# A change to a kernel

A Trainium2 kernel in raw Bass. Each change is traced through the code before it is run; then its result is given, and at the end why.

## The inputs

From the reference program:

~~~python
D_MODEL = 1024
BATCH = 1
SEQ = 512
DEPTH = 1
N_MIXERS = 2
N_HYENA_LAYERS = (DEPTH + N_MIXERS - 1) // N_MIXERS
N_NA_LAYERS = DEPTH // N_MIXERS
GRID_W = 64
RMS_EPS = 1e-6
HY_SHORT_CONV = 3
HY_EMB_DIM = 33
HY_N_BANDS = (HY_EMB_DIM - 1) // 2
HY_FILTER_WIDTH = 64
HY_FAST_DECAY_PCT = 0.3
HY_SLOW_DECAY_PCT = 1.5
HY_DECAY_TARGET = 1e-2
NA_HEADS = 16
NA_HEAD_DIM = D_MODEL // NA_HEADS
NA_KH = 8
NA_KW = 16
FFN_HIDDEN = -(-8 * D_MODEL // (3 * 256)) * 256
DEPTH_2 = 2
CHUNK = 64
N_MEM = 256
A_GROUPS = 4
A_GROUP_DIM = 128
A_WIDTH = A_GROUPS * A_GROUP_DIM
A_BLOCK = 128
FOX_HEADS = 8
FOX_HEAD_DIM = 64
FOX_WIDTH = FOX_HEADS * FOX_HEAD_DIM
Q_BLOCK = 128
POOL_WINDOWS = (2, 4, 8, 16)
POOL_GROUP_DIM = 128
POOL_WIDTH = len(POOL_WINDOWS) * POOL_GROUP_DIM
CONV_WIDTH = 512
CONV_K = 3
MIX_WIDTH = 1024
EVEN_IN = 2 * A_WIDTH + 3 * FOX_WIDTH + FOX_HEADS
ODD_IN = POOL_WIDTH + 3 * CONV_WIDTH
XA_HEADS = 4
XA_HEAD_DIM = 128
XA_WIDTH = XA_HEADS * XA_HEAD_DIM
def setup_inputs(seed=0):
    out = dict(first_inputs(seed))
    for name, value in second_inputs(seed + 1).items():
        if name != "x":
            out[name + "_2"] = value
    return out
def setup_inputs(seed=0):
    import zlib
    import numpy as np
    out = dict(_drawn_inputs(seed))
    spreads = {}
    factors = {'norm_ffn': 2.74,
     'hy_f_b1': 8.0,
     'hy_f_b2': 8.0,
     'hy_f_b3': 8.0,
     'hy_f_freq': 8.0,
     'g_xa_2': 8.0,
     'g_mem_2': 5.503,
     'xa_gq_2': 8.0,
     'xa_gk_2': 8.0,
     'e_g_qn_2': 6.017,
     'e_g_kn_2': 5.236,
     'o_s_pool_2': 2.932}
    for name, (base, spread) in spreads.items():
        noise = np.random.default_rng([zlib.crc32(name.encode()), seed]).standard_normal(out[name].shape)
        drawn = base * np.exp(spread * noise) if base else spread * noise
        out[name] = __import__('jax').numpy.asarray(drawn.astype(out[name].dtype))
    for name, factor in factors.items():
        out[name] = (out[name] * factor).astype(out[name].dtype)
    return out
~~~

## The kernel

This version passes the check below. Parts that the changes do not touch are left out, as marked.

~~~python
import math
from contextlib import ExitStack, contextmanager
import numpy as np
import concourse.bass as bass
from concourse import mybir
P = 128
T = 512
D = 1024
KT = D // P
TT = T // P
FF = -(-(8 * D) // (3 * 256)) * 256
FT = FF // P
# ... lines 13 to 18 left out
HEADS, HD = 8, 64
XH, XD = 4, 128
CH = 64
MIXED_AT = 58 * 1024
TWO_PI = (6.28125, 1.9340515136718750e-3, 1.2556659146e-6)
PI_BELOW = 3.1415925
NF = 2 * T
HALF = D // 2
# ... lines 27 to 31 left out
def param_columns():
    col, at = {}, 0
# ... lines 34 to 81 left out
def fox_vector_steps():
# ... lines 83 to 89 left out
    for p in range(PAIRS):
        for qt in range(TT):
            if p + 1 < PAIRS:
                scores(p + 1, qt)
            elif waiting:
                order.append(waiting.pop())
# ... lines 96 to 100 left out
class Count:
    def __init__(self, sem, step=1):
        self.sem, self.step, self.n, self.i, self.per = sem, step, 0, None, 0
    def value(self, back=0):
        v = self.step * (self.n - back)
        return v if self.i is None else self.i * (self.step * self.per) + v
    def next(self, k=1):
        self.n += k
        return self.value()
# ... lines 110 to 119 left out
def build(nc, ins, out):
# ... lines 121 to 127 left out
    def at(name, shape, dtype=F32, offset=None):
        size = 4 * int(np.prod(shape[1:]))
        if offset is None:
            offset = base[0]
            base[0] = -(-(offset + size) // 32) * 32
        assert offset + size <= END, name
        return nc.alloc_sbuf_tensor_at(name, list(shape), dtype, offset=offset)
# ... lines 135 to 141 left out
    x_at = base[0]
# ... lines 143 to 160 left out
    def par(name, k=0, rows=P):
        return param[0:rows, COL[name] + k:COL[name] + k + 1]
# ... lines 163 to 170 left out
    put, _ = area()
# ... lines 172 to 187 left out
    s_hi = put("s_hi", [P, TT, HALF], F32R)
    s_lo = put("s_lo", [P, TT, HALF], F32R)
# ... lines 190 to 193 left out
    late_h, _ = area(h3_at)
    odd_part = late_h("odd_part", [P, 2, HALF])
    prod = late_h("prod", [P, 2, HALF])
    g_pm = at("g_pm", [P, 2, 2, 2, HALF], offset=tmp_at)
    padded, _ = area(tmp_at)
    zbuf = [padded(f"zpad{j}", [P, T + 2]) for j in range(2)]
    tap_abs = tmp[3:5]
    net, _ = area(zpad_at)
    window = [net(f"window{j}", [P, HALF]) for j in range(2)]
    tap0 = net("tap0", [P, HALF])
    feat = net("feat", [33, T])
    fw1 = net("fw1", [33, 64])
    fw2 = net("fw2", [64, 64])
    fw3 = net("fw3", [64, 64])
# ... lines 208 to 213 stand in the diff
        y_lo_at = start + 8 * 4 * HALF
        y_hi.append(at(f"y_hi{half}", [P, 8, HALF], F32R, offset=start))
        y_lo.append(at(f"y_lo{half}", [P, 8, HALF], F32R, offset=y_lo_at))
        y_raw.append(at(f"y_raw{half}", [P, 8, HALF], offset=y_lo_at))
    put, _ = area()
# ... lines 219 to 223 left out
    late, _ = area()
# ... lines 225 to 231 left out
    late, _ = area(v_at)
    q_raw = late("q_raw", [P, TT, T])
# ... lines 234 to 241 left out
    late, _ = area(pos[0] + 8192)
# ... lines 243 to 245 left out
    late, _ = area(pos[0] + 16384 + 8192)
    k_raw = late("k_raw", [P, TT, T])
    ye_hi = put("ye_hi", [P, KT, T], F32R)
    ye_lo = put("ye_lo", [P, KT, T], F32R)
    late, _ = area(tmp_at)
# ... lines 251 to 255 left out
    late, _ = area(a_at)
# ... lines 257 to 284 left out
    late_x, _ = area(mem_at)
    xo_hi = late_x("xo_hi", [P, XH, T], F32R)
    xo_lo = late_x("xo_lo", [P, XH, T], F32R)
    put, _ = area()
# ... lines 289 to 293 left out
    put, _ = area(region + MIXED_AT)
# ... lines 295 to 297 left out
    acc = ctx.enter_context(nc.psum_tensor("acc", [P, 4, 512], F32))
    aux = ctx.enter_context(nc.psum_tensor("aux", [P, 4, 512], F32))
    def sem(name):
        return ctx.enter_context(nc.semaphore(name))
    raw_ready = [sem(f"raw_ready{s}") for s in range(2)]
    raw_clear = sem("raw_clear")
    w_hi_ready = sem("w_hi_ready")
    w_lo_ready = sem("w_lo_ready")
    w_passed = sem("w_passed")
    acc_ready = sem("acc_ready")
    acc_free = sem("acc_free")
    aux_ready = sem("aux_ready")
    aux_free = sem("aux_free")
    act_input = sem("act_input")
# ... lines 312 to 318 stand in the diff
    y_hi_ready = sem("y_hi_ready")
    y_lo_ready = sem("y_lo_ready")
    pool_step = sem("pool_step")
    sq_ready = sem("sq_ready")
# ... lines 323 to 325 left out
    in_x = [sem(f"in_x{j}") for j in range(4)]
    in_ident, in_const, in_filter = sem("in_ident"), sem("in_const"), sem("in_filter")
    in_gain, in_param = sem("in_gain"), sem("in_param")
    in_half = [sem(f"in_half{h}") for h in range(2)]
# ... lines 330 to 336 stand in the diff
    FOX_BLOCK = 18 + FT + 12 + 11 + 2
    CROSS_BLOCKS = [FOX_BLOCK + 2, FOX_BLOCK + 2 + 8 + FT + 12 + 8 + 4]
    n_blocks = [0]
    block_outs = []
    mark, acc_mark = {}, {}
# ... lines 342 to 368 left out
    def _(pe):
        lo_seen, acc_freed, aux_freed = Count(w_lo_ready), Count(acc_free), Count(aux_free)
        inputs, squares, scaled = Count(pe_input), Count(sq_ready), Count(probs_scaled)
        n_acc, n_aux, scores = [0], [0], [0]
        def block_done(outs):
            block_outs.append(outs + scores[0] if outs else 0)
            if outs:
                scores[0] = 0
        def open_acc(name=None):
            acc_mark[name] = n_acc[0]
            if n_acc[0] >= 4:
                pe.wait_ge(acc_free, acc_freed.next())
            n_acc[0] += 1
            return acc[:, (n_acc[0] - 1) % 4, :]
        def open_aux(name=None):
            if n_aux[0] >= 4:
                pe.wait_ge(aux_free, aux_freed.next())
            mark[name] = n_aux[0]
            n_aux[0] += 1
            return aux[:, (n_aux[0] - 1) % 4, :]
        def aux_result(name):
            pe.wait_ge(aux_free, mark[name] + 1)
# ... lines 391 to 402 left out
        def acc_result(name):
            pe.wait_ge(acc_free, acc_mark[name] + 1)
        def wide_block(r_hi, r_lo, kt=KT, outs=2, between=None, wait_from=KT, n=T, rows=P, name=None,
                       inside=None, each=None):
            wh, wl = block_in(kt, rows * outs, whole=kt * rows * outs <= HALF_BLK)
            for o in range(outs):
# ... lines 409 to 421 left out
                last.then_inc(acc_ready, 1)
# ... lines 423 to 425 left out
        def token_blocks(l_hi, l_lo, tiles, name=None, between=None, inside=None):
            banks = []
            for b in range(2):
                wh, wl = block_in(4, 512)
                for t in range(tiles):
# ... lines 431 to 434 left out
                    for k in range(4):
                        if t == 0 and k == 2:
                            second_half()
                        ts = slice(t * P, (t + 1) * P)
                        last = exact(banks[t], l_hi[:, 4 * b + k, ts], l_lo[:, 4 * b + k, ts], wh[:, k, :], wl[:, k, :],
                                     b == 0 and k == 0, b == 1 and k == 3)
                    if b == 1:
                        last.then_inc(acc_ready, 1)
# ... lines 443 to 447 left out
        def stats(sums=sumsq, wait=True):
            if wait:
                pe.wait_ge(acc_free, n_acc[0] - 2)
            bank = open_aux("stats")
            nc.tensor.matmul(bank, ones[:, :], sums[:, :], start=True, stop=True).then_inc(aux_ready, 1)
        def stats_columns(*sums):
            bank = open_aux("stats_columns")
            for j, s in enumerate(sums):
                for t in range(TT):
# ... lines 457 to 468 stand in the diff
        def out_projection(r_hi, r_lo, ready=0, after_first=None):
            for j in range(4):
                wide_block(r_hi, r_lo, wait_from=ready if j == 0 else KT)
# ... lines 472 to 497 left out
        def taps(half, n):
# ... lines 499 to 502 left out
            for r in range(2):
# ... lines 504 to 507 left out
                nc.tensor.matmul(bank, h3[:, n * P:(n + 1) * P], f_wout[:, r, :], start=True, stop=True)\
                    .then_inc(aux_ready, 3 if last_taps and r else 1)
# ... lines 510 to 519 left out
        def signal(half):
            for t in range(TT):
                par, j = t // 2, t % 2
                transposes(("s", half, t), [s_t[:, 4 * half + ct, 256 * j:256 * (j + 1)]
                                            .rearrange("c (n two) -> c two n", two=2)[:, par, :] for ct in range(4)])
        def tap_norms():
# ... lines 526 to 533 left out
            last.then_inc(aux_ready, 4)
        def forward(what, half, f, in_acc):
            for par in range(2):
                for trig in range(2):
                    name = (what, half, f, 2 * par + trig)
# ... lines 539 to 545 stand in the diff
                        last = exact(bank, fwd_hi[:, n, cs], fwd_lo[:, n, cs], r_hi[:, n, :], r_lo[:, n, :],
                                     n == 2 * par, n == 2 * par + 1)
                    last.then_inc(acc_ready if in_acc else aux_ready, 1)
        def inverse(half, in_acc):
            banks = [open_acc(("y", half, ct)) if in_acc else open_aux(("y", half, ct)) for ct in range(4)]
            for j in range(2):
                pe.wait_ge(y_lo_ready, 2 * (2 * half + j + 1))
                for ct in range(4):
                    cs = slice(ct * P, (ct + 1) * P)
                    for odd in range(2):
                        ns = slice(256 * odd, 256 * (odd + 1))
                        for t in (j, 2 + j):
                            last = exact(banks[ct][:, ns], y_hi[half][:, 4 * odd + t, cs], y_lo[half][:, 4 * odd + t, cs],
                                         inv_hi[:, t, ns], inv_lo[:, t, ns], t == 0 and not odd, t == 3 and odd == 1)
                    if j == 1:
                        last.then_inc(acc_ready if in_acc else aux_ready, 1)
        pe.wait_ge(acc_free, 12)
        signal(0)
        fwd_hi, fwd_lo = block_in(TT, 512, whole=True)
        pe.wait_ge(eo_ready, 2 * TT)
        forward("G", 0, 0, True)
        tap_norms()
# ... lines 568 to 589 stand in the diff
            pe.wait_ge(acc_free, first + k + 1)
            transposes(("out", k), [x[:, k, t * P:(t + 1) * P] for t in range(TT)])
        def swiglu(last=False):
            wide_block(a_hi, a_lo, inside=stats, wait_from=0)
# ... lines 594 to 599 left out
            h_in, first = [0], n_acc[0]
            for pair in range(4):
                banks = []
                for k0, k1 in DOWN:
                    wh, wl = block_in(k1 - k0, 256)
                    for o in range(2):
# ... lines 606 to 618 left out
                        if k1 == FT:
                            mm.then_inc(acc_ready, 1)
# ... lines 621 to 629 left out
        def even_sums():
            pe.wait_ge(acc_free, n_acc[0] - 2)
            stats_columns(sumsq, tmp[4])
        def even_roots():
            operand()
            for first in (40, 44):
# ... lines 636 to 639 left out
                last.then_inc(aux_ready, 1)
        def gmlp(g):
# ... lines 642 to 645 left out
            last.then_inc(aux_ready, 1)
        def gmlps():
            operand()
            pe.wait_ge(g_scaled, TT)
            for g in range(4):
                gmlp(g)
        wide_block(a_hi, a_lo, inside=even_sums, wait_from=0)
# ... lines 653 to 655 left out
        token_blocks(a_hi, a_lo, TT, name="g")
        wh, wl = block_in(KT, 8, whole=True)
        bank = open_acc("f")
        open_acc("f spare")
        for k in range(KT):
            last = exact(bank[0:8, :], wh[:, k, :], wl[:, k, :], a_hi[:, k, :], a_lo[:, k, :], k == 0, k == KT - 1)
        last.then_inc(acc_ready, 2)
# ... lines 663 to 669 stand in the diff
        token_blocks(a_hi, a_lo, TT, name="v", between=lambda: head_transposes("k", k_raw))
        operand()
        aux_result(("k", PAIRS - 1))
        assert n_acc[0] % 2 == 0
        def mixed_values(p):
# ... lines 675 to 688 left out
            last.then_inc(aux_ready, 1)
        for what, p, qt in FOX_PE:
            n = P * (qt + 1)
            if what == "S":
# ... lines 693 to 695 left out
                for l, r in ((q_hi, k_hi), (q_hi, k_lo), (q_lo, k_hi)):
                    for j in range(2):
                        rows = slice(HD * j, HD * (j + 1))
                        nc.tensor.matmul(banks[j][:, 0:n], l[rows, p, qt * P:(qt + 1) * P], r[rows, p, 0:n],
                                         start=l is q_hi and r is k_hi, stop=False)
                for j in range(2):
                    h, rows = 2 * p + j, slice(HD * j, HD * j + 40)
                    nc.tensor.matmul(banks[j][:, 0:n], sel_r[rows, h:h + 1].to_broadcast([40, P]), decay_r[rows, 0:n],
                                     start=False, stop=False)
                for j in range(2):
                    nc.tensor.matmul(banks[j][:, n - 2 * P:n], ident_r[:, :], mask_r if qt else mask_0,
                                     start=False, stop=True)                        .then_inc(acc_ready, 1)
            elif what == "T":
                pe.wait_ge(probs_scaled, scaled.next(2))
# ... lines 710 to 718 left out
        banks = [open_acc(("mixed", o)) for o in range(2)]
# ... lines 720 to 730 left out
        for o in range(2):
            cs, k = slice(o * P, (o + 1) * P), KT - 1
            exact(banks[o], wh[:, k, cs], wl[:, k, cs], ye_hi[:, k, :], ye_lo[:, k, :], False, True).then_inc(acc_ready, 1)
        block_done(2)
        memory_transposes(0)
        for _ in range(3):
            wide_block(ye_hi, ye_lo)
        def cross(layer):
# ... lines 739 to 742 left out
            def query_columns(first):
# ... lines 744 to 753 left out
                last.then_inc(aux_ready, 1)
            def scores_of(h):
                acc_result((("query", layer, h // 2), h % 2))
                for j in range(2):
# ... lines 758 to 763 left out
                    last.then_inc(acc_ready, 1)
            def turn(h):
                pe.wait_ge(probs_scaled, scaled.next())
# ... lines 767 to 769 left out
            def mix(h):
# ... lines 771 to 778 left out
                last.then_inc(aux_ready, 1)
# ... lines 780 to 816 left out
        wide_block(a_hi, a_lo, inside=stats, wait_from=0)
# ... lines 818 to 831 left out
        swiglu(last=True)
    @block.vector
    def _(dve):
        V = nc.vector
        acc_done, acc_read = Count(acc_ready), Count(acc_free)
        aux_done, aux_read = Count(aux_ready), Count(aux_free)
        to_act, from_act, to_pe, steps = Count(act_input), Count(act_result), Count(pe_input), Count(dve_step)
        n_acc, n_aux = [0], [0]
# ... lines 840 to 845 left out
        def signal_with(ins, counter):
# ... lines 847 to 849 left out
        def step(ins):
            signal_with(ins, steps)
            settle()
        def for_act(ins):
            signal_with(ins, to_act)
# ... lines 855 to 858 left out
        def take_acc():
            settle()
            dve.wait_ge(acc_ready, acc_done.next())
            n_acc[0] += 1
            return acc[:, (n_acc[0] - 1) % 4, :]
        def free_acc(ins, again=False):
            signal_with(ins, acc_read)
            if again:
                settle()
        def take_aux():
            settle()
            dve.wait_ge(aux_ready, aux_done.next())
            n_aux[0] += 1
            return aux[:, (n_aux[0] - 1) % 4, :]
        def free_aux(ins, again=False):
            signal_with(ins, aux_read)
            if again:
                settle()
        def inverse_root(dst, src, n, scratch, psum, eps):
            half, t = scratch
            first = V.tensor_scalar(half, src, 0.5 / n, 0.5 * eps, ALU.mult, ALU.add)
# ... lines 880 to 897 left out
        def halve(hi, lo, src, last=for_pe):
# ... lines 899 to 910 left out
        def add_square(k, sums, square, last=None):
# ... lines 912 to 916 left out
        def residual(next_gain, after_second=None):
            add = lambda k, bank: V.tensor_tensor(x[:, k, :], x[:, k, :], bank, ALU.add)
            normed_sum(add, next_gain, after_second)
        def normed_sum(add, next_gain, after_second=None):
# ... lines 921 to 935 left out
        for k in range(KT):
            bank, gain = take_aux(), par("norm_mix", k)
            acted()
            for_pe(V.scalar_tensor_tensor(a_lo[:, k, :], bank, gain, a_hi[:, k, :].bitcast(F32), ALU.mult, ALU.subtract))
# ... lines 940 to 954 stand in the diff
        conv_bias = small[:, 104:128]
        step(V.tensor_tensor(conv_bias, conv_weight(0), conv_weight(1), ALU.add))
        step(V.tensor_tensor(conv_bias, conv_bias, conv_weight(2), ALU.add))
        step(V.tensor_tensor(conv_bias, conv_bias, param[:, COL["hy_b_in"]:COL["hy_b_in"] + 24], ALU.mult))
# ... lines 959 to 975 left out
        def taps(half, n):
# ... lines 977 to 982 left out
            if half:
                dve.wait_ge(eo_ready, 2 * (n + 1))
# ... lines 985 to 991 left out
        for b in range(12):
            j, part = b // 3, b % 3
# ... lines 994 to 1001 left out
        def take_four(in_acc):
            settle()
            done, count = (acc_done, n_acc) if in_acc else (aux_done, n_aux)
            dve.wait_ge(done.sem, done.next(4))
# ... lines 1006 to 1008 left out
        def free_four(ins, in_acc):
            freed = acc_read if in_acc else aux_read
            ins.then_inc(freed.sem, 4)
            freed.next(4)
            newest[0] = freed
# ... lines 1014 to 1020 stand in the diff
            V.tensor_tensor(g_pm[:, f, 1, :, :], banks[:, 0:2, :], odd_part[:, :, :], ALU.subtract)
            free_four(V.tensor_tensor(g_pm[:, f, 0, :, :], banks[:, 0:2, :], odd_part[:, :, :], ALU.add), in_acc)
        def both(bank):
            return bank.to_broadcast([P, 2, HALF])
        def signal_sums(in_acc, last=for_act):
            banks = take_four(in_acc)
            acted()
# ... lines 1028 to 1037 stand in the diff
                step(V.tensor_tensor(banks[:, b:b + 2, :], both(banks[:, b + 1:b + 2, :]), g, ALU.mult))
# ... lines 1039 to 1044 stand in the diff
            free_four(V.tensor_tensor(raw[:, 6 + f, :], banks[:, 0, :], prod[:, 1, :], ALU.subtract), in_acc)
        def by_parity(ap):
            return ap.rearrange("p (n two) -> p two n", two=2)
        def gated(half, ct, in_acc):
            k = 4 * half + ct
            bank = (take_acc() if in_acc else take_aux()).rearrange("p (two n) -> p two n", two=2)
            step(V.scalar_tensor_tensor(bank, bank, small[:, 32 + k:33 + k], by_parity(s_t[:, k, :]), ALU.mult, ALU.add))
            (free_acc if in_acc else free_aux)(V.tensor_tensor(by_parity(s_t[:, k, :]), bank, by_parity(x0[:, k, :]), ALU.mult))
# ... lines 1053 to 1055 left out
            halve(c_hi[:, k, :], c_lo[:, k, :], s_t[:, k, :])
        signal(0)
        norms = take_four(False)[:, 3, 0:8]
        free_four(V.reciprocal(small[:, 32:40], norms), False)
# ... lines 1060 to 1084 stand in the diff
                   lambda k: ("norm_ffn", k))
        def hidden_pair(first):
            for j in range(2):
                free_acc(V.tensor_tensor(tmp[j][:, :], take_acc(), rstd[:, :], ALU.mult))
# ... lines 1089 to 1124 left out
        for j, ins in enumerate(newton(small[:, 40:48], small[:, 60:68], small[:, 68:76])):
# ... lines 1126 to 1146 left out
        dve.wait_ge(acc_free, acc_read.value())
# ... lines 1148 to 1150 left out
        ins = V.tensor_tensor(gate[:, :], f_bank[0:8, :], rstd[0:8, :], ALU.mult)
        ins.then_inc(acc_free, 2)
# ... lines 1153 to 1166 left out
        def spatial_gate(g):
            bank = take_aux()
            step(V.scalar_tensor_tensor(bank.rearrange("p (n t) -> p n t", n=TT), bank.rearrange("p (n t) -> p n t", n=TT),
                                        par("e_g_v_2", g), bs_bc[:, g:g + 1, :].to_broadcast([P, TT, P]), ALU.mult, ALU.add))
            free_aux(V.tensor_tensor(u_t[:, g, :], bank, u_t[:, g, :], ALU.mult), again=True)
        def spatial_low(g):
            acted()
# ... lines 1174 to 1185 stand in the diff
            by_time = row_sums[:, cs].rearrange("p (t h) -> p t h", h=HEADS)
            step(V.scalar_tensor_tensor(by_time, by_time, 1.0 / HD,
# ... lines 1188 to 1196 stand in the diff
                acted()
                free_aux(V.scalar_tensor_tensor(lo[:, i, :], bank, gain, hi[:, i, :].bitcast(F32), ALU.mult, ALU.subtract))
        step(V.tensor_scalar(small[:, 1:2], par("e_g_qn_2"), HD ** -0.5, None, ALU.mult))
        spatial_gate(0)
# ... lines 1201 to 1223 left out
        def next_aux():
            dve.wait_ge(aux_ready, aux_done.next())
# ... lines 1226 to 1228 left out
        for what, p, qt in FOX_DVE + [("O", PAIRS - 1, 0)]:
            n = P * (qt + 1)
            if what == "S":
                dve.wait_ge(acc_ready, acc_done.next(2))
# ... lines 1233 to 1237 left out
            elif what == "R":
                dve.wait_ge(acc_free, exp_done[p, qt])
# ... lines 1240 to 1265 left out
        def cross(layer):
# ... lines 1267 to 1277 left out
            for m in range(2):
                scale = small[:, 32 + 4 * m:36 + 4 * m].rearrange("p (h one) -> p h one", one=1).to_broadcast([P, XH, P])
# ... lines 1280 to 1313 left out
            def inverse(h):
                dve.wait_ge(acc_free, exp_done[h])
                i = 4 * (h % 3)
                signal_with(V.reciprocal(small[:, 76 + i:80 + i], small[:, 8 + i:12 + i]), inverted)
# ... lines 1318 to 1420 left out
    def _(act):
        S = nc.scalar
        evac, results, steps, inputs = Count(acc_free), Count(act_result), Count(act_step), Count(act_input)
        outs_done, passed = Count(acc_ready), Count(w_passed)
        raw = [Count(r, 16) for r in raw_ready]
        n_split = [0]
        def split_next():
            b = n_split[0]
            if b >= len(block_outs):
                return
            act.wait_ge(raw_ready[b % 2], raw[b % 2].next())
            if b >= 2:
                outs = block_outs[b - 2]
                if outs:
                    act.wait_ge(acc_ready, outs_done.next(outs))
                else:
                    act.wait_ge(w_passed, passed.next())
            for half in BLK_HALVES:
                S.activation(w_hi[b % 2][:, half], w_raw[b % 2][:, half], ACT.Copy).then_inc(w_hi_ready, 1)
            n_split[0] += 1
        def result(ins):
            ins.then_inc(act_result, 1)
        def step(ins):
            ins.then_inc(act_step, 1)
            act.wait_ge(act_step, steps.next())
        def given(k=1):
            act.wait_ge(act_input, inputs.next(k))
        def evacuated(k=1):
            act.wait_ge(acc_free, evac.next(k))
# ... lines 1450 to 1457 left out
        def residual(gain, blocks=4, per=2, after_second=None):
            for b in range(blocks):
                for k in range(per * b, per * (b + 1)):
                    new_x(k, par(*gain(k)))
                    if k == per * (b + 1) - 1:
                        split_next()
                    if k == 1 and after_second:
                        after_second()
# ... lines 1466 to 1472 stand in the diff
                split_next()
            n = mark[("x", k)]
            act.wait_ge(aux_ready, n + 1)
            if k >= 2:
                act.wait_ge(aux_free, n - 1)
            S.activation(tmp[k % 2][:, :], aux[:, n % 4, :], ACT.Square)
            if k == 0:
                act.wait_ge(aux_free, n)
# ... lines 1481 to 1490 left out
        def even_odd_hi(n):
            S.activation(e_hi[:, n, :], eo[:, 0, n, :], ACT.Copy)
            S.activation(o_hi[:, n, :], eo[:, 1, n, :], ACT.Copy).then_inc(eo_hi_ready, 1)
        def tap_halves(half, n):
            last = mark[("taps", half, n, 1)]
            act.wait_ge(eo_formed, TT * half + n + 1)
# ... lines 1497 to 1499 left out
            S.activation(tap_abs[1][:, :], aux[:, last % 4, :], ACT.Abs)                .then_inc(aux_free, 4 if (half, n) == (1, TT - 1) else 2)
            if half == 0:
                even_odd_hi(n)
            if (half, n) == (0, TT - 1):
                half_inputs(act, 1)
        for b in range(12):
# ... lines 1506 to 1512 stand in the diff
                        tap_halves(*TAPS_AFTER[b - 1])
                row = part * KT + 2 * j + e
                act.wait_ge(z_ready, 2 * b + e + 1)
# ... lines 1516 to 1521 stand in the diff
            if name in acc_mark:
                act.wait_ge(acc_ready, acc_mark[name] + 1)
                return acc
            act.wait_ge(aux_ready, mark[name] + 1)
            return aux
        def freed(name):
            if name in acc_mark:
                act.wait_ge(acc_free, acc_mark[name] + 1)
            else:
# ... lines 1531 to 1543 stand in the diff
                if odd:
                    freed(("S", half, f, 3))
                ts = slice(4 * odd + f, 4 * odd + 4, 2)
                S.activation(y_hi[half][:, ts, :], y_raw[half][:, ts, :], ACT.Copy).then_inc(y_hi_ready, 1)
# ... lines 1548 to 1552 left out
        odd_copy("G", 0, 0)
        freed(("G", 0, 0, 3))
        odd_copy("G", 0, 1)
        for n in range(TT):
# ... lines 1557 to 1589 stand in the diff
                if j:
                    split_next()
                evacuated()
                result(S.activation(tmp[j][:, :], tmp[j][:, :], ACT.Silu))
# ... lines 1594 to 1627 left out
        for i, scale in ((0, 0.0), (1, 1.0), (2, 0.0)):
# ... lines 1629 to 1632 left out
        for t in range(TT):
# ... lines 1634 to 1636 left out
            act.wait_ge(acc_ready, n + 1)
            S.activation(g_tok[:, t, :], acc[:, n % 4, :], ACT.Gelu_apprx_tanh, scale=small[:, 40 + t:41 + t]).then_inc(acc_free, 1)
            act.wait_ge(acc_free, n + 1)
# ... lines 1640 to 1642 left out
        for t in range(TT):
# ... lines 1644 to 1646 left out
            ins_.then_inc(g_scaled, 1)
        split_next()
        given()
        evac.next(2)
        step(S.activation(tmp[4][0:8, :], gate[:, :], ACT.Abs))
        step(S.activation(gate_log[:, :], tmp[4][0:8, :], ACT.Exp, scale=-1.0))
        result(S.activation(gate_log[:, :], gate_log[:, :], ACT.Ln, bias=1.0))
# ... lines 1654 to 1664 stand in the diff
                act.wait_ge(aux_ready, n + 1)
                result(S.activation(hi[:, i, :], aux[:, n % 4, :], ACT.Copy, scale=gain))
# ... lines 1667 to 1680 stand in the diff
        split_next()
        for t in range(TT):
            n = acc_mark[("v", t)]
            act.wait_ge(acc_ready, n + 1)
            for j in range(2):
                ins_ = S.activation(one_of_pair(v_hi, t, j), by_pair(acc[:, n % 4, :])[:, :, j, :], ACT.Copy,
                                    scale=small[:, 40 + t:41 + t])
# ... lines 1688 to 1690 left out
        for what, p, qt in FOX_PE + [("O", PAIRS - 1, 0)]:
            n = P * (qt + 1)
            if what == "S":
                given()
                for j in range(2):
# ... lines 1696 to 1698 left out
                    S.activation(prob_e[j][qt][:, :], bank, ACT.Exp, bias=small[:, 8 + i:9 + i],
                                 accum_out=small[:, 16 + i:17 + i]).then_inc(acc_free, 1)
            elif what == "T":
                for j in range(1 if qt < 2 else 2):
                    m = mark[("T", p, qt, j)]
                    act.wait_ge(aux_ready, m + 1)
                    result(S.activation(turned(pt_hi, p, qt, j), from_bank(aux[:, m % 4, :], qt), ACT.Copy))
            else:
                m = mark[("O", p)]
                act.wait_ge(aux_ready, m + 1)
# ... lines 1709 to 1711 left out
        def memory(layer):
# ... lines 1713 to 1717 left out
            for j in range(4):
                n = mark[("mem", layer, j)]
                act.wait_ge(aux_ready, n + 1)
                for e in range(2):
                    k = 2 * j + e
                    ins_ = S.activation(m_hi[:, k, :], aux[:, n % 4, e * M:(e + 1) * M], ACT.Copy,
                                        scale=par("g_mem_2", 8 * layer + k))
# ... lines 1725 to 1727 left out
        def cross(layer):
            def acc_bank(name):
                n = acc_mark[name]
                act.wait_ge(acc_ready, n + 1)
                return acc[:, n % 4, :]
            def aux_bank(name):
                n = mark[name]
                act.wait_ge(aux_ready, n + 1)
# ... lines 1736 to 1740 left out
            def exponentials(h):
                for j in range(2):
# ... lines 1743 to 1745 left out
                    for e in range(2):
                        c, s = 4 * h + 2 * j + e, 8 + 4 * (h % 3) + 2 * j + e
                        ins_ = S.activation(xp[h % 3][:, 2 * j + e, :], bank[:, e * M:(e + 1) * M], ACT.Exp,
                                            scale=small[:, 96 + c:97 + c], bias=small[:, 88 + 2 * i + e:89 + 2 * i + e],
                                            accum_out=small[:, s:s + 1])
                    ins_.then_inc(acc_free, 1)
# ... lines 1752 to 1764 left out
            for m in range(2):
                bank = aux_bank(("key", layer, m))
                result(S.activation(xk_hi[:, :, m * P:(m + 1) * P], bank.rearrange("p (h c) -> p h c", h=XH), ACT.Copy,
                                    scale=small[:, 1:2]))
# ... lines 1769 to 1795 left out
        for j in range(2):
# ... lines 1797 to 1799 left out
            if j == 0:
                for g in range(4):
                    n = mark[("pool", g)]
                    act.wait_ge(aux_ready, n + 1)
# ... lines 1804 to 1816 left out
    def _(pool):
# ... lines 1818 to 1820 left out
        def lo_half(s):
            for half in BLK_HALVES:
                pool.wait_ge(w_hi_ready, hi_seen.next())
                nc.gpsimd.tensor_tensor(w_lo[s][:, half], w_raw[s][:, half], w_hi[s][:, half].bitcast(F32), ALU.subtract)\
                    .then_inc(w_lo_ready, 1)
        def add_taps(half, n):
            pool.wait_ge(aux_free, mark[("taps", half, n, 1)] + 1)
# ... lines 1828 to 1834 left out
        def even_odd_lo(n):
            pool.wait_ge(eo_hi_ready, eo_seen.next())
            for hi, lo, j in ((e_hi, e_lo, 0), (o_hi, o_lo, 1)):
                nc.gpsimd.tensor_tensor(lo[:, n, :], eo[:, j, n, :], hi[:, n, :].bitcast(F32), ALU.subtract)\
                    .then_inc(eo_ready, 1)
        steps, eo_seen = Count(pool_step), Count(eo_hi_ready)
# ... lines 1841 to 1865 stand in the diff
                lo_half(1)
                first += 1
            if end - first > 1:
# ... lines 1869 to 1887 left out
        first = FOX_BLOCK
        for block in CROSS_BLOCKS:
# ... lines 1890 to 1896 left out
            first = block + 7
        lo_blocks(first, len(block_outs))
    @block.sync
    def _(sp):
# ... lines 1901 to 1910 left out
        def rows(w):
# ... lines 1912 to 1975 left out
        for k in range(KT):
            sp.wait_ge(aux_free, mark[("out", k)] + 1)
# ... lines 1978 to 1981 left out
def kernel(**inputs):
# ... lines 1983 to 1987 left out
    arrays, ins = {}, {}
    given = {n: _np.ascontiguousarray(a) for n, a in inputs.items() if not n.startswith("na_")}
    for name, a in {**given, **shape_constants()}.items():
        arrays[f"in_{name}"] = a
        ins[name] = nc.dram_tensor(f"in_{name}", a.shape, _mybir.dt.from_np(a.dtype), kind="ExternalInput").ap()
# ... lines 1993 to 1996 left out
~~~

## The check

Each version is built for the chip and then run in the instruction-level simulator with its race detector on. The run must end, and the outputs must be finite and agree with the reference within bounds. A version can fail by a data race, a semaphore race, a deadlock, NaN or inf, wrong values, a read of memory that it has not written, or a refusal by the build. The simulator fills memory that was never written with NaN and refuses most reads of bytes that still belong to an earlier tile.

## Change 1, to the kernel above

~~~diff
--- before.py
+++ after.py
@@ -208,6 +208,8 @@
     hbuf = net("hbuf", [64, T])
     kbuf = net("kbuf", [64, T])
     eo = at("eo", [P, 2, TT, HALF], offset=x_at)
+    s_hi = [s_hi, at("s_hi1", [P, TT, HALF], F32R, offset=x_at)]
+    s_lo = [s_lo, at("s_lo1", [P, TT, HALF], F32R, offset=x_at + 4 * TT * HALF)]
     x_again = at("x_again", [P, TT, D], offset=zpad_at)
     y_hi, y_lo, y_raw = [], [], []
     for half, start in enumerate((a_at, eo_at)):
@@ -312,7 +314,7 @@
     act_result = sem("act_result")
     act_step = sem("act_step")
     sine_ready = sem("sine_ready")
-    z_ready, eo_formed = sem("z_ready"), sem("eo_formed")
+    z_ready, eo_formed, g_summed = sem("z_ready"), sem("eo_formed"), sem("g_summed")
     tap_sum = sem("tap_sum")
     eo_hi_ready = sem("eo_hi_ready")
     eo_ready = sem("eo_ready")
@@ -330,7 +332,7 @@
     in_even, in_pool = sem("in_even"), sem("in_pool")
     in_x_again = sem("in_x_again")
     in_mem = [sem(f"in_mem{n}") for n in range(2)]
-    g_scaled = sem("g_scaled")
+    g_scaled, raw_scaled = sem("g_scaled"), sem("raw_scaled")
     sums_inverted, probs_scaled = sem("sums_inverted"), sem("probs_scaled")
     DOWN = [(0, 8), (8, 15), (15, 22)]
     assert DOWN[-1][1] == FT
@@ -457,12 +459,12 @@
                     last = nc.tensor.matmul(bank[:, TT * j + t:TT * j + t + 1], s[:, t * P:(t + 1) * P], ones[:, 0:1],
                                             start=True, stop=True)
             last.then_inc(aux_ready, 1)
-        def transposes(name, parts):
-            bank = open_aux(name)
+        def transposes(name, parts, in_acc=False):
+            bank = open_acc(name) if in_acc else open_aux(name)
             for j, part in enumerate(parts):
                 n = part.shape[0]
                 last = nc.tensor.transpose(bank[:, j * P:j * P + n], part, ident[0:n, 0:n])
-            last.then_inc(aux_ready, 1)
+            last.then_inc(acc_ready if in_acc else aux_ready, 1)
         def plain(name, l, r, rows=P, n=T):
             bank = open_aux(name)
             nc.tensor.matmul(bank[0:rows, 0:n], l, r, start=True, stop=True).then_inc(aux_ready, 1)
@@ -539,7 +541,7 @@
                     if what == "G":
                         r_hi, r_lo = ((e_hi, e_lo), (o_hi, o_lo))[trig]
                     else:
-                        r_hi, r_lo = s_hi, s_lo
+                        r_hi, r_lo = s_hi[half], s_lo[half]
                     bank = open_acc(name) if in_acc else open_aux(name)
                     cs = slice(256 * trig + P * f, 256 * trig + P * (f + 1))
                     for n in (2 * par, 2 * par + 1):
@@ -568,22 +570,23 @@
         forward("G", 0, 1, False)
         aux_result(("s", 0, TT - 1))
         forward("S", 0, 0, True)
+        pe.wait_ge(acc_free, 24)
+        signal(1)
         forward("S", 0, 1, False)
         pe.wait_ge(eo_ready, 4 * TT)
         forward("G", 1, 0, True)
-        signal(1)
-        forward("G", 1, 1, True)
         aux_result(("s", 1, TT - 1))
-        forward("S", 1, 0, False)
-        forward("S", 1, 1, True)
-        block_done(20)
+        forward("S", 1, 0, True)
+        forward("G", 1, 1, False)
+        forward("S", 1, 1, False)
+        block_done(16 + 1)
         pe.wait_ge(in_x_again, 16)
         for k in range(KT):
-            transposes(("x again", k), [x_again[:, t, k * P:(k + 1) * P] for t in range(TT)])
+            transposes(("x again", k), [x_again[:, t, k * P:(k + 1) * P] for t in range(TT)], in_acc=True)
         inv_hi, inv_lo = block_in(4, T, whole=True)
-        inverse(0, False)
-        inverse(1, True)
-        block_done(4)
+        inverse(0, True)
+        inverse(1, False)
+        block_done(KT - 1 + 4)
         operand(4)
         out_projection(c_hi, c_lo, ready=4)
         def out_transposes(k, first):
@@ -663,7 +666,7 @@
         block_done(2)
         token_blocks(a_hi, a_lo, TT, name="q", inside=gmlps)
         def head_transposes(name, raw):
-            acc_result((name, TT - 1))
+            pe.wait_ge(raw_scaled, 1 if name == "q" else 2)
             for i in range(PAIRS):
                 transposes((name, i), [raw[:, t, i * P:(i + 1) * P] for t in range(TT)])
         token_blocks(a_hi, a_lo, TT, name="k", between=lambda: head_transposes("q", q_raw))
@@ -940,15 +943,15 @@
             add_square(k, sumsq, tmp[k % 2], last=free_aux)
         free_aux(V.tensor_copy(param[:, :], take_aux()[:, 0:NCOL]), again=True)
         def layer_argument(j):
-            bank = take_aux()
-            free_aux(V.tensor_scalar(hbuf[:, :], bank[0:64, :], par("hy_f_b%d" % (j + 1), rows=64),
-                                     par("hy_f_freq", rows=64), ALU.add, ALU.mult), again=True)
+            h = take_aux()[0:64, :]
+            step(V.tensor_scalar(h, h, par("hy_f_b%d" % (j + 1), rows=64), par("hy_f_freq", rows=64), ALU.add, ALU.mult))
             magic = 1.5 * 2.0 ** 23
-            step(V.tensor_scalar(kbuf[:, :], hbuf[:, :], 1.0 / (2 * math.pi), magic, ALU.mult, ALU.add))
+            step(V.tensor_scalar(kbuf[:, :], h, 1.0 / (2 * math.pi), magic, ALU.mult, ALU.add))
             step(V.tensor_scalar(kbuf[:, :], kbuf[:, :], -magic, None, ALU.add))
             for part in TWO_PI:
-                step(V.scalar_tensor_tensor(hbuf[:, :], kbuf[:, :], -part, hbuf[:, :], ALU.mult, ALU.add))
-            for_act(V.tensor_scalar(hbuf[:, :], hbuf[:, :], PI_BELOW, -PI_BELOW, ALU.min, ALU.max))
+                step(V.scalar_tensor_tensor(h, kbuf[:, :], -part, h, ALU.mult, ALU.add))
+            ins = V.tensor_scalar(hbuf[:, :], h, PI_BELOW, -PI_BELOW, ALU.min, ALU.max)
+            free_aux(ins)
         layer_argument(0)
         def conv_weight(i):
             return param[:, COL["hy_conv_w"] + 24 * i:COL["hy_conv_w"] + 24 * (i + 1)]
@@ -1014,7 +1017,7 @@
         def signal(half):
             banks = take_four(False)
             acted()
-            free_four(V.tensor_tensor(s_lo[:, :, :], banks[:, :, :], s_hi[:, :, :].bitcast(F32), ALU.subtract), False)
+            free_four(V.tensor_tensor(s_lo[half][:, :, :], banks[:, :, :], s_hi[half][:, :, :].bitcast(F32), ALU.subtract), False)
         def filter_sums(f, in_acc):
             banks = take_four(in_acc)
             acted()
@@ -1028,10 +1031,19 @@
             step(V.tensor_tensor(banks[:, 2:4, :], banks[:, 0:2, :], odd_part[:, :, :], ALU.subtract))
             last(V.tensor_tensor(banks[:, 0:2, :], banks[:, 0:2, :], odd_part[:, :, :], ALU.add))
             settle()
-        def products(half, f, in_acc):
+        def sums_elsewhere(in_acc):
+            done, freed, count = (acc_done, acc_read, n_acc) if in_acc else (aux_done, aux_read, n_aux)
+            done.next(4)
+            freed.next(4)
+            count[0] += 4
+        def products(half, f, in_acc, inside=None):
             banks = acc if in_acc else aux
             raw = y_raw[half]
+            if half:
+                dve.wait_ge(g_summed, f + 1)
             for sign in range(2):
+                if sign and inside:
+                    inside()
                 b = 2 * sign
                 g = g_pm[:, f, sign, :, :]
                 step(V.tensor_tensor(prod[:, :, :], both(banks[:, b:b + 1, :]), g, ALU.mult))
@@ -1039,6 +1051,8 @@
                 re, im = (prod[:, 0, :], prod[:, 1, :]) if sign else (banks[:, 1, :], banks[:, 0, :])
                 V.tensor_tensor(re, prod[:, 0, :], banks[:, b + 1, :], ALU.subtract)
                 step(V.tensor_tensor(im, prod[:, 1, :], banks[:, b, :], ALU.add))
+            if (half, f) == (1, 0):
+                dve.wait_ge(aux_ready, mark[("G", 1, 1, 3)] + 1)
             V.tensor_tensor(raw[:, f, :], banks[:, 1, :], prod[:, 0, :], ALU.add)
             for_act(V.tensor_tensor(raw[:, 2 + f, :], banks[:, 0, :], prod[:, 1, :], ALU.add))
             V.tensor_tensor(raw[:, 4 + f, :], banks[:, 1, :], prod[:, 0, :], ALU.subtract)
@@ -1060,25 +1074,24 @@
         filter_sums(0, True)
         filter_sums(1, False)
         signal_sums(True)
-        products(0, 0, True)
+        products(0, 0, True, inside=lambda: signal(1))
         signal_sums(False)
         products(0, 1, False)
-        filter_sums(0, True)
-        signal(1)
-        filter_sums(1, True)
-        signal_sums(False)
-        products(1, 0, False)
-        signal_sums(True, last=step)
-        products(1, 1, True)
-        aux_done.next(KT)
-        aux_read.next(KT)
-        n_aux[0] += KT
-        gated(0, 0, False)
+        sums_elsewhere(True)
+        signal_sums(True)
+        products(1, 0, True)
+        sums_elsewhere(False)
+        signal_sums(False, last=step)
+        products(1, 1, False)
+        acc_done.next(KT)
+        acc_read.next(KT)
+        n_acc[0] += KT
+        gated(0, 0, True)
         for ct in range(1, 4):
-            gated(0, ct, False)
+            gated(0, ct, True)
             gated_low(0, ct - 1)
         for ct in range(4):
-            gated(1, ct, True)
+            gated(1, ct, False)
             gated_low(*((1, ct - 1) if ct else (0, 3)))
         gated_low(1, 3)
         normed_sum(lambda k, bank: V.scalar_tensor_tensor(x[:, k, :], bank, par("hy_b_out", k), x[:, k, :], ALU.add, ALU.add),
@@ -1174,12 +1187,11 @@
             halve(ye_hi[:, g, :], ye_lo[:, g, :], u_t[:, g, :], last=step)
         def by_head(ap):
             return ap.rearrange("p (h d) -> p h d", h=HEADS)
+        scaled = Count(raw_scaled)
         def normalized_heads(raw, first, end):
             scr = [row_small[:, 32 * i:32 * (i + 1)] for i in range(4)]
             row_sums, mult, half, square = scr
-            banks = []
             for t in range(first, end):
-                banks.append(take_acc())
                 acted()
                 step(V.tensor_reduce(row_sums[:, 8 * t:8 * t + 8], by_head(tmp[t][:, :]), axis=AX.X, op=ALU.add))
             cs = slice(8 * first, 8 * end)
@@ -1188,9 +1200,13 @@
                                         eps_of[:, first:end].rearrange("p (t one) -> p t one", one=1)
                                         .to_broadcast([P, end - first, HEADS]), ALU.mult, ALU.add))
             root(mult[:, cs], row_sums[:, cs], 1, (half[:, cs], square[:, cs]), psum=False, eps=0.0)
-            for t, bank in zip(range(first, end), banks):
+            n_acc[0] += end - first
+            acc_done.next(end - first)
+            dve.wait_ge(acc_free, acc_read.next(end - first))
+            for t in range(first, end):
                 scale = mult[:, 8 * t:8 * t + 8].rearrange("p (h one) -> p h one", one=1).to_broadcast([P, HEADS, HD])
-                free_acc(V.tensor_tensor(by_head(raw[:, t, :]), by_head(bank), scale, ALU.mult))
+                ins = V.tensor_tensor(by_head(raw[:, t, :]), by_head(raw[:, t, :]), scale, ALU.mult)
+            (signal_with if end == TT else lambda ins, _: step(ins))(ins, scaled)
         def heads_low(hi, lo, gain):
             for i in range(PAIRS):
                 bank = take_aux()
@@ -1466,7 +1482,7 @@
         act.dma_start(ca[:, 0:P], ins["const_a"][:, 0:P]).then_inc(in_ident, 16)
         act.dma_start(row_a[0:8, :], ins["norm_mix"].rearrange("a (r c) -> (a r) c", c=P)).then_inc(in_gain, 16)
         def sine(j):
-            given()
+            act.wait_ge(aux_free, mark[("layer", j)] + 1)
             S.activation(h3[:, :] if j == 2 else hbuf[:, :], hbuf[:, :], ACT.Sin).then_inc(sine_ready, 1)
         for k in range(KT):
             if k == 2:
@@ -1506,7 +1522,6 @@
             j, part = b // 3, b % 3
             for e in range(2):
                 if e:
-                    split_next()
                     if b in (1, 2):
                         sine(b)
                     if b - 1 in TAPS_AFTER:
@@ -1516,6 +1531,7 @@
                 evac.next()
                 result(S.activation(acc[:, (2 * b + e) % 4, :], zbuf[e][:, 0:T], ACT.Identity,
                                     bias=small[:, 104 + row:105 + row], scale=par("hy_conv_w", row)))
+            split_next()
             if b in TAPS_AFTER:
                 windows(*TAPS_AFTER[b])
         def banks_of(name):
@@ -1531,13 +1547,20 @@
                 act.wait_ge(aux_free, mark[name] + 1)
         def signal(half):
             banks = banks_of(("s", half, TT - 1))
-            result(S.activation(s_hi[:, :, :], banks[:, :, :], ACT.Copy))
+            if half:
+                act.wait_ge(eo_ready, 4 * TT)
+            result(S.activation(s_hi[half][:, :, :], banks[:, :, :], ACT.Copy))
             for ct in range(4):
                 k = 4 * half + ct
                 S.activation(s_t[:, k, :], s_t[:, k, :], ACT.Copy, scale=par("hy_skip", k))
         def odd_copy(what, half, f):
             banks = banks_of((what, half, f, 3))
             result(S.activation(odd_part[:, :, :], banks[:, 2:4, :], ACT.Copy))
+        def filter_copy(f, in_acc):
+            given()
+            banks = banks_of(("G", 1, f, 3))
+            S.activation(g_pm[:, f, 0, :, :], banks[:, 0:2, :], ACT.Copy)
+            S.activation(odd_part[:, :, :], banks[:, 2:4, :], ACT.Copy).then_inc(acc_free if in_acc else aux_free, 4)
         def spectrum_high(half, f):
             given()
             for odd in range(2):
@@ -1557,33 +1580,32 @@
             even_odd_hi(n)
         freed(("G", 0, 1, 3))
         odd_copy("S", 0, 0)
+        signal(1)
         given()
         odd_copy("S", 0, 1)
+        act.dma_start(x_again[:, :, :], ins["x"][0].rearrange("(t p) d -> p t d", p=P)).then_inc(in_x_again, 16)
         spectrum_high(0, 0)
-        given()
-        odd_copy("G", 1, 0)
+        filter_copy(0, True)
+        act.wait_ge(g_summed, 1)
+        odd_copy("S", 1, 0)
         spectrum_high(0, 1)
-        signal(1)
-        freed(("G", 1, 0, 3))
-        odd_copy("G", 1, 1)
-        freed(("G", 1, 1, 3))
-        odd_copy("S", 1, 0)
-        given()
+        filter_copy(1, False)
+        act.wait_ge(g_summed, 2)
         odd_copy("S", 1, 1)
-        act.dma_start(x_again[:, :, :], ins["x"][0].rearrange("(t p) d -> p t d", p=P)).then_inc(in_x_again, 16)
+        for k in range(KT):
+            n = acc_mark[("x again", k)]
+            act.wait_ge(acc_ready, n + 1)
+            S.activation(x[:, k, :], acc[:, n % 4, :], ACT.Copy).then_inc(acc_free, 1)
+        spectrum_high(1, 0)
         split_next()
-        spectrum_high(1, 0)
-        for k in range(KT):
-            n = mark[("x again", k)]
-            act.wait_ge(aux_ready, n + 1)
-            S.activation(x[:, k, :], aux[:, n % 4, :], ACT.Copy).then_inc(aux_free, 1)
         spectrum_high(1, 1)
         for half in range(2):
             for ct in range(4):
                 if (half, ct) == (1, 3):
+                    act.wait_ge(aux_ready, mark[("y", 1, 3)] + 1)
                     split_next()
                 gated_high(half, ct)
-        evac.next(24)
+        evac.next(16 + KT + 4)
         residual(lambda k: ("norm_ffn", k))
         def hidden_pair(first):
             for j in range(2):
@@ -1654,11 +1676,13 @@
         def spatial_high(g):
             act.wait_ge(aux_free, mark[("gmlp", g)] + 1)
             result(S.activation(ye_hi[:, g, :], u_t[:, g, :], ACT.Copy))
-        def raw_squares(name, first, end):
+        def raw_squares(name, raw, first, end):
             for t in range(first, end):
                 n = acc_mark[(name, t)]
                 act.wait_ge(acc_ready, n + 1)
                 result(S.activation(tmp[t][:, :], acc[:, n % 4, :], ACT.Square))
+                act.wait_ge(acc_free, n)
+                S.activation(raw[:, t, :], acc[:, n % 4, :], ACT.Copy).then_inc(acc_free, 1)
         def heads_high(name, hi, gain):
             for i in range(PAIRS):
                 n = mark[(name, i)]
@@ -1667,14 +1691,14 @@
         spatial_high(0)
         spatial_high(1)
         split_next()
-        raw_squares("q", 0, 2)
+        raw_squares("q", q_raw, 0, 2)
         spatial_high(2)
-        raw_squares("q", 2, 4)
+        raw_squares("q", q_raw, 2, 4)
         split_next()
         spatial_high(3)
         heads_high("q", q_hi, small[:, 1:2])
         split_next()
-        raw_squares("k", 0, 4)
+        raw_squares("k", k_raw, 0, 4)
         evac.next(2 * TT)
         split_next()
         heads_high("k", k_hi, par("e_g_kn_2"))
@@ -1841,25 +1865,33 @@
         lo_half(0)
         lo_half(1)
         for b in range(12):
-            lo_half(b % 2)
             if b - 1 in TAPS_AFTER:
                 half, n = TAPS_AFTER[b - 1]
                 add_taps(half, n)
                 if half == 0:
                     even_odd_lo(n)
-        def spectrum_low(half):
-            for f in range(2):
-                for odd in range(2):
-                    ts = slice(4 * odd + f, 4 * odd + 4, 2)
-                    pool.wait_ge(y_hi_ready, y_seen.next())
-                    nc.gpsimd.tensor_tensor(y_lo[half][:, ts, :], y_raw[half][:, ts, :], y_hi[half][:, ts, :].bitcast(F32),
-                                            ALU.subtract).then_inc(y_lo_ready, 1)
+            lo_half(b % 2)
+        def spectrum_low(half, f):
+            for odd in range(2):
+                ts = slice(4 * odd + f, 4 * odd + 4, 2)
+                pool.wait_ge(y_hi_ready, y_seen.next())
+                nc.gpsimd.tensor_tensor(y_lo[half][:, ts, :], y_raw[half][:, ts, :], y_hi[half][:, ts, :].bitcast(F32),
+                                        ALU.subtract).then_inc(y_lo_ready, 1)
+        def filter_sums(f, freed, marks):
+            pool.wait_ge(freed, marks[("G", 1, f, 3)] + 1)
+            nc.gpsimd.tensor_tensor(g_pm[:, f, 1, :, :], g_pm[:, f, 0, :, :], odd_part[:, :, :], ALU.subtract)
+            nc.gpsimd.tensor_tensor(g_pm[:, f, 0, :, :], g_pm[:, f, 0, :, :], odd_part[:, :, :], ALU.add)\
+                .then_inc(g_summed, 1)
         y_seen = Count(y_hi_ready)
         for n in range(TT):
             even_odd_lo(n)
-        spectrum_low(0)
+        spectrum_low(0, 0)
+        filter_sums(0, acc_free, acc_mark)
+        spectrum_low(0, 1)
+        filter_sums(1, aux_free, mark)
+        spectrum_low(1, 0)
         lo_half(0)
-        spectrum_low(1)
+        spectrum_low(1, 1)
         lo_half(1)
         def lo_blocks(first, end):
             if first % 2:
~~~

### Trace

1. Hunks in order:
- `s_hi`/`s_lo` become lists; half 1 sits at `x_at`, 8192 B each, over the 16384 B of `eo`.
- New semaphores `g_summed` and `raw_scaled`.
- `transposes` can use acc. `forward("S")` picks the half. PE order and `block_done` counts change; "x again" and `inverse(0)` go to acc, `inverse(1)` to aux.
- `head_transposes` waits on `raw_scaled`.
- `layer_argument` works in the PSUM bank, and `sine` waits on `aux_free`.
- DVE: `signal(1)` runs inside `products(0, 0)`, and half 1's `filter_sums` leaves.
- Q/K: ACT copies the bank to `raw`, and DVE scales it in place.
- ACT: `split_next` moves to the end of each `b`; `filter_copy` is new; the `x_again` DMA is earlier.
- Pool: `lo_half` moves, `spectrum_low` is split by f, and `filter_sums` is new.

2. acc count. The twelve blocks give 24. Then G00 takes 24..27, S00 28..31, G10 32..35, S10 36..39, "x again" 40..47 and y0 48..51, so 52 in all. ACT's `evac.next(16 + KT + 4)` is 28, and 24+28=52. DVE takes G00 and S00 itself, skips four by `sums_elsewhere(True)`, takes S10, skips KT, then takes four: 52. `block_done(16 + 1)` and `KT - 1 + 4`=11 add to 28 acc_ready increments. These agree.

3. aux order. PE: s0, norms, G01, s1, S01, G11, S11, y1. DVE: signal(0), norms, G01, signal(1) inside `products(0, 0)`, S01, skip four, S11, `gated(1, ct, False)`. The same order. Both streams shift by a multiple of four banks (+4 and -4), so later `% 4` indices stay in step.

4. ACT/DVE handshakes. Results from ACT: S00, signal(1), S01, S10, S11. DVE's `acted()`: `signal_sums` S00, `signal(1)`, S01, S10, S11. Inputs to ACT: sums S00, products 00, sums S01, products 01, sums S10, products 10, products 11. ACT's `given()`: before odd_copy S01, spectrum(0,0), filter_copy(0), spectrum(0,1), filter_copy(1), spectrum(1,0), spectrum(1,1). Seven against seven, in matching order; S11 uses `last=step`.

5. Does `filter_copy(0)` overwrite `g_pm` or `odd_part` in use? Its `given()` is the S01 sums, issued after all of `products(0, 0)`, and `odd_part` has been read there. `filter_copy(1)` follows the S10 sums, after `products(0, 1)`. Pool waits `marks[("G", 1, f, 3)] + 1`, reached by ACT's +4. Pool's first instruction reads `g_pm[f, 0]` and its second overwrites it. Each Q7 core owns its partitions and takes instructions in order, so no cross-core read arises, and the Trainium skill's GPSIMD page warns only of partitions a different core wrote; it does not say that the race detector accepts such a write after read without a wait. `g_summed` follows both. ACT waits for 1 and 2 before each `odd_copy`, and DVE waits `f + 1` before reading `g_pm`. Likely closed.

6. Can ACT and DVE increments of acc_free mix? DVE frees S00 (to 32) before the S01 sums that release `filter_copy(0)`, giving 36. DVE frees S10 only after `g_summed` 1, giving 40. "x again" 0 is bank 40, opened at acc_free ≥ 37, hence after S10's +4. y0's four opens need 45..48, so ACT's eight copies precede DVE's frees. On aux, S01 is freed before the S10 sums that release `filter_copy(1)`, and S11 after `g_summed` 2. No wait can be met by the wrong party.

7. Who still uses `eo` when s_hi1 lands? ACT's `signal(1)` has `act.wait_ge(eo_ready, 4 * TT)`: 16 increments, two per n over eight n, so Pool has read all of `eo`, and ACT's own copies are covered by the same wait, since Pool waits `eo_hi_ready` for them first. DVE writes s_lo1 after `acted()`. PE reads them after `aux_result(("s", 1, TT - 1))`. `x[:, k, :]` overwrites the region only after "x again" on acc_ready, behind forward S11 on PE, whose matmuls complete in order.

8. Does y_raw half 1 overwrite e/o operands that G11 still reads, now that G11 follows S10? `dve.wait_ge(aux_ready, mark[("G", 1, 1, 3)] + 1)` stands before the first raw write of (1, 0). `y_hi` half 1 follows that product's `for_act`. G11 needs only S01 freed, so no cycle forms.

9. x_again early. Its neighbours `window`, `tap0`, `hbuf` lie in the same bytes. ACT's `signal(1)` precedes the DMA and has waited for Pool's last `even_odd_lo`, behind all taps. `odd_copy("S", 0, 1)` has waited for PE through S01. The rest of the layout is left out; `prod`, `g_pm` and y were already live beside `x_again` before.

10. Weight slots. Two early splits plus twelve cover blocks 0..13. Split 14 waits 17 increments, including "x again" 0, which is behind S11 on PE, so the forward block is done. Split 15 would see only y0's increments while inverse(1) still reads slot 1; `act.wait_ge(aux_ready, mark[("y", 1, 3)] + 1)` covers that. Pool's `lo_half(0)` sits between spectrum_low(1,0) and (1,1), as ACT's split does.

11. Loop move. At b=1 ACT now does `sine(1)`, then split 3; where `b - 1` is in `TAPS_AFTER`, Pool does `add_taps`, then `lo_half`. A cycle would need PE to place layer 1 or a tap behind block b+2. PE's placement is left out; the printed `TAPS_AFTER[b - 1]` indicates after block b-1. No cycle shows.

12. `layer_argument`. `scalar_tensor_tensor` has one PSUM input, `h`, with `kbuf` in SBUF, and writes fp32: legal. Each `step` settles. `hbuf` is rewritten only after the next layer's aux_ready, so PE has read it. `for_act` and `given()` leave together. The PE name `("layer", j)` is left out.

13. Q/K. ACT squares bank n, waits acc_free n, copies and frees. DVE waits `acc_read.next(end - first)` before scaling `raw`, and PE waits `raw_scaled` 1 or 2. Freed acc no longer proves that DVE has read `tmp[t]`: can k's squares overwrite it? `heads_high("q", ...)` precedes them on ACT and needs the q transposes, which wait `raw_scaled` 1, after every q reduction. Closed. Prior tenants of `q_raw`'s bytes are left out.

14. Forecast: nothing printed fails. The riskiest access is s_hi1 over `eo`, closed by `act.wait_ge(eo_ready, 4 * TT)`; next is raw half 1 over G11's operands, closed by the aux_ready wait. What remains is the unseen layout, the PE placement in the block loop and the Pool pair of step 5. A pass is expected.

Verdict before the run: it passes the check (chance of passing: 82 in 100).

### Result

The version passed the check. It also gave the right result on a Trainium2 chip.

## Why change 1 passed

A near version failed with a data race:

~~~text
RaceCondition: Single-core race (core 0)
WRITE(w_hi1_57) without proper synchronization with prior op READ(w_hi1_57) which is PE instruction #1078, but this WRITE is only synchronized with PE instructions through #1075.
Prior Instruction I-1433 :  PE Matmult out=[dt.float32@aux_set+1536:[[2048, 128], [1, 256]]] in=[dt.float32r@w_hi1_57_set+512:[[2048, 128], [1, 256]], dt.float32r@y_lo1_109_set+896:[[4096, 128], [1, 128]]] start_tensor_calc=False stop_tensor_calc=False tile_size=(128, 128) tile_position=(0, 0) 
[cut]
~~~

From that version to this one:

~~~diff
--- before.py
+++ after.py
@@ -1603,4 +1603,5 @@
             for ct in range(4):
                 if (half, ct) == (1, 3):
+                    act.wait_ge(aux_ready, mark[("y", 1, 3)] + 1)
                     split_next()
                 gated_high(half, ct)
~~~

The riskiest place is the weight slot that `inverse(1, False)` reads. Its results now go to aux, so they signal `aux_ready`. `split_next` for block 15 refills slot 1 after waiting on `acc_ready` for block 13's outs, `KT - 1 + 4` = 11: seven "x again" transposes and the four banks of `inverse(0, True)`. None of these follows `inverse(1)` on PE. Before the change `inverse(1, True)` signalled `acc_ready`, and `block_done(4)` counted it.

`act.wait_ge(aux_ready, mark[("y", 1, 3)] + 1)` closes this. The increment rides on the last matmul of `ct` 3, and the PSUM page says matmuls complete in program order.

The near version lacks that one line. Its message has a write of `w_hi1` unordered with PE #1078, which writes aux at 1536 (bank 3) and reads `y_lo1` at 896 = 512 + 384: row 1, `ct` 3, `j` = 1 of `inverse(1)`. The write was ordered only through #1075, likely the last matmul of `ct` 2, reached through `gated_high` (left out). The rule that a slot's refill must follow its last reader comes from the code and the message. The message does not print the writing instruction; the split is likely it.

The trace in hindsight. Step 10 decided it: it named slot 1, `inverse(1)` and the line that closes the hazard, and the near run confirms it. One phrase there is false: "Split 15 would see only y0's increments". It waits for 11: seven from "x again" and four from y0. The conclusion stands. The other counts recheck: 52 acc banks, 28 increments, seven `given()` against seven inputs, 16 `eo_ready` increments. Steps 9, 11, 12 and 13 rested in part on left-out lines (layout, PE placement in the block loop, the name `("layer", j)`, prior tenants of `q_raw`). The pass settles those doubts for the check, and the separate chip run gave the right result.

To carry over. When a matmul group that reads a double-buffered weight slot is moved to other PSUM banks and so to another completion semaphore, recount whether the wait guarding that slot's refill still covers its last reader.
